# A change to a kernel

A Trainium2 kernel in raw Bass. Each change is traced through the code before it is run; then its result is given, and at the end why.

## The inputs

From the reference program:

~~~python
D_MODEL = 2048
BATCH = 1
SEQ = 512
DEPTH = 1
D_MIX = D_MODEL
D_LRU = D_MIX // 2
N_LRU_BLOCKS = 16
LRU_BLOCK = D_LRU // N_LRU_BLOCKS
CONV_WIDTH = 4
LRU_C = 8.0
D_ATT = D_MIX - D_LRU
ATT_HEAD_DIM = 128
N_ATT_HEADS = D_ATT // ATT_HEAD_DIM
Q_BLOCK = 128
D_FF = 4 * D_MODEL
N_MOD = 6
EPS = 1e-6
D_IN_PROJ = 2 * D_LRU + 3 * D_ATT + N_ATT_HEADS
kernel_name = "hymba_rglru_fox_sandwich_adaln"
_drawn_inputs = setup_inputs
def setup_inputs(seed: int = 0) -> dict:
    key = jax.random.key(seed)
    ks = jax.random.split(key, 24)
    L, D = DEPTH, D_MODEL
    nrm = jax.random.normal
    def gain(k, n):
        return 1.0 + 0.05 * nrm(k, (L, n), jnp.float32)
    a0 = jax.random.uniform(ks[12], (L, D_LRU), jnp.float32, minval=0.9, maxval=0.999)
    return {
        "x": nrm(ks[0], (BATCH, SEQ, D), jnp.float32),
        "c": nrm(ks[1], (BATCH, D), jnp.float32),
        "w_ada": 0.5 * nrm(ks[2], (L, D, N_MOD * D), jnp.float32) * D ** -0.5,
        "b_ada": 0.01 * nrm(ks[3], (L, N_MOD * D), jnp.float32),
        "g_pre_mix": gain(ks[4], D),
        "g_post_mix": gain(ks[5], D),
        "g_pre_mlp": gain(ks[6], D),
        "g_post_mlp": gain(ks[7], D),
        "w_in": nrm(ks[8], (L, D, D_IN_PROJ), jnp.float32) * D ** -0.5,
        "conv_w": nrm(ks[9], (L, CONV_WIDTH, D_LRU), jnp.float32) * CONV_WIDTH ** -0.5,
        "conv_b": 0.01 * nrm(ks[10], (L, D_LRU), jnp.float32),
        "w_rg": nrm(ks[11], (L, N_LRU_BLOCKS, LRU_BLOCK, LRU_BLOCK), jnp.float32) * LRU_BLOCK ** -0.5,
        "b_rg": 0.01 * nrm(ks[13], (L, D_LRU), jnp.float32),
        "w_ig": nrm(ks[14], (L, N_LRU_BLOCKS, LRU_BLOCK, LRU_BLOCK), jnp.float32) * LRU_BLOCK ** -0.5,
        "b_ig": 0.01 * nrm(ks[15], (L, D_LRU), jnp.float32),
        "lru_lambda": jnp.log(a0) - jnp.log1p(-a0),
        "b_forget": jax.random.uniform(ks[16], (L, N_ATT_HEADS), jnp.float32, minval=1.0, maxval=4.0),
        "g_lru_out": gain(ks[17], D_LRU),
        "g_att_out": gain(ks[18], D_ATT),
        "w_out": nrm(ks[19], (L, D_MIX, D), jnp.float32) * D_MIX ** -0.5,
        "w_ff1": nrm(ks[20], (L, D, D_FF), jnp.float32) * D ** -0.5,
        "w_ff2": nrm(ks[21], (L, D_FF, D), jnp.float32) * D_FF ** -0.5,
    }
def setup_inputs(seed=0):
    import zlib
    import numpy as np
    out = dict(_drawn_inputs(seed))
    spreads = {}
    factors = {'b_ada': 3.546,
     'g_pre_mix': 3.179,
     'g_post_mix': 3.594,
     'g_pre_mlp': 3.634,
     'g_post_mlp': 3.89,
     'conv_b': 8.0,
     'b_rg': 57.955,
     'b_ig': 48.554,
     'g_lru_out': 5.506,
     'g_att_out': 5.555}
    for name, (base, spread) in spreads.items():
        noise = np.random.default_rng([zlib.crc32(name.encode()), seed]).standard_normal(out[name].shape)
        drawn = base * np.exp(spread * noise) if base else spread * noise
        out[name] = __import__('jax').numpy.asarray(drawn.astype(out[name].dtype))
    for name, factor in factors.items():
        out[name] = (out[name] * factor).astype(out[name].dtype)
    return out
~~~

## The kernel

This version passes the check below. Parts that the changes do not touch are left out, as marked.

~~~python
from contextlib import ExitStack
import concourse.bass as bass
from concourse import mybir
F32 = mybir.dt.float32
F32R = mybir.dt.float32r
ALU = mybir.AluOpType
ACT = mybir.ActivationFunctionType
AX = mybir.AxisListType.X
P = 128
EPS = 1e-6
LRU_C = 8.0
MASKED = -1e30
RING = 4
COLS = 512
LAG = 3
def hybrid_layer(nc, x, c, w_ada, b_ada, g_pre_mix, g_post_mix, g_pre_mlp, g_post_mlp, w_in, conv_w, conv_b,
                 w_rg, b_rg, w_ig, b_ig, lru_lambda, b_forget, g_lru_out, g_att_out, w_out, w_ff1, w_ff2, out):
    S, D = x.shape[1], x.shape[2]
    D_LRU, D_ATT, D_FF = conv_b.shape[1], g_att_out.shape[1], w_ff1.shape[2]
    HEADS = b_forget.shape[1]
    DH = D_ATT // HEADS
# ... lines 22 to 24 left out
    NT = S // P
# ... lines 26 to 31 left out
    out2 = out.rearrange("b s d -> (b s) d")
# ... lines 33 to 35 left out
    for which, (_, j0, j1) in enumerate(PASSES):
# ... lines 37 to 59 left out
        main_pos[n] = len(stream)
        stream.append(("w", n))
        ada_of[n] = []
        for _ in range(ada_after(n)):
            a = len(ada_pos)
            ada_of[n].append(a)
            ada_pos[a] = len(stream)
            stream.append(("ada", a))
    POS_MLP = len(stream)
    assert len(ada_pos) == 16 * 8
    HALVES = KT
    PRODUCTS = 14
    W_BEFORE = [1, 1, 1, 1, 1, 1, 1, 1, 1, 1, 2, 2, 2, 0]
    W_MADE = {1: 2, 3: 3, 5: 4, 7: 5, 9: 6, 10: 7, 11: 8, 13: 9}
    assert sum(W_BEFORE) == HALVES
    A11, S_1, S_2, S_4, S_3, A12, A22 = range(7)
    SUM_OF = {1: 1, 2: 2, 4: 3, 6: 4}
    READS_BEFORE = [0, 1, 2, 3, 4, 6, 7]
# ... lines 78 to 83 stand in the diff
    COLUMNS = {cg: i for i, cg in enumerate((0, 1, 2, 3, 8, 9, 10, 11))}
    ROWS = {cg: i for i, cg in enumerate((4, 5, 6, 7, 12, 13, 14, 15))}
    def width(n):
        return 3 * P if n < U_LAST and FIRST_UNITS[n][0] is None else COLS
    def place(pos):
        return pos % RING, 16 * (pos // RING + 1)
    def unit(n):
        return (*place(main_pos[n]), n % RING)
    def lo_count(n):
        return n + 1
    with ExitStack() as ctx:
        def sb(name, shape, dt=F32):
            return ctx.enter_context(nc.sbuf_tensor(name, shape, dt))
        def sem(name):
            return ctx.enter_context(nc.semaphore(name))
        def overlay(*specs):
            with ExitStack() as phase:
                return [phase.enter_context(nc.sbuf_tensor(n, s, d)) for n, s, d in specs]
# ... lines 102 to 115 left out
        stat = sb("stat", [P, 96])
# ... lines 117 to 136 left out
        _, xr, yg, G1, xr2, x1diag, junk2, yq, _, w1_raw = overlay(
            ("pad4", [P, 64 * 256], F32), ("xr", [P, 2, D], F32), ("yg", [P, NT, D], F32), ("G1", [P, D], F32),
            ("xr2", [P, D], F32), ("x1diag", [P, NT, P], F32), ("junk2", [P, COLS], F32), ("yq", [P, 2, COLS], F32),
            ("pad8", [P, 416], F32), ("w1_raw", [P, 2, 2 * COLS], F32))
        x1r, G2, junk3, gated = overlay(("x1r", [P, NT, D], F32), ("G2", [P, D], F32), ("junk3", [P, 2, COLS], F32),
                                        ("gated", [P, 2, 2, COLS], F32))
# ... lines 143 to 148 left out
        y2 = yg
# ... lines 150 to 152 left out
        def tile_cols(rows, t, part):
            return rows[:, t, :].rearrange("p (s r c) -> p s r c", s=2, r=2)[:, :, part, :]
        def rest(t, r):
            return y2[:, t, LAST_COLS[2 + r] * COLS:(LAST_COLS[2 + r] + 1) * COLS]
# ... lines 157 to 165 left out
        x1_scr = nc.dram_tensor("x1_scratch", [S, D], F32, kind="Internal").ap()
# ... lines 167 to 205 left out
        mix_std, mix_sum, fin_sum = sem("mix_std"), sem("mix_sum"), sem("fin_sum")
        gw_zero = sem("gw_zero")
        xr_in = [sem(f"xr_in{t}") for t in range(NT)]
        x1_done, x1_ssq, x1_sum, x1_std, x1diag_ready, x1_stored = (
            sem(n) for n in ("x1_done", "x1_ssq", "x1_sum", "x1_std", "x1diag_ready", "x1_stored"))
        x1t_done, x1t_act, x1t_dve, rstd_spread, h2_hi_ready, h2_scaled, h2_lo_ready = (
            sem(n) for n in ("x1t_done", "x1t_act", "x1t_dve", "rstd_spread", "h2_hi_ready", "h2_scaled", "h2_lo_ready"))
        mix_tile, out_tile = sem("mix_tile"), sem("out_tile")
        w1_in = [sem(f"w1_in{i}") for i in range(2)]
        w2_in = [sem(f"w2_in{i}") for i in range(4)]
        w1_hi, w1_lo, w1_used = sem("w1_hi"), sem("w1_lo"), sem("w1_used")
        w1_first_lo = sem("w1_first_lo")
        first_half = sem("first_half")
        w2_sum, w2_hi, w2_lo, product_done, product_read = (
            sem(n) for n in ("w2_sum", "w2_hi", "w2_lo", "product_done", "product_read"))
        relu_done, u_done, u_sum, op_hi_ready, op_lo_ready = (
            sem(n) for n in ("relu_done", "u_done", "u_sum", "op_hi_ready", "op_lo_ready"))
        y2_zero, unit_done, y2_done = sem("y2_zero"), sem("unit_done"), sem("y2_done")
# ... lines 224 to 229 stand in the diff
        BY_ACT = [(0, 0), (0, 1), (0, 2), (0, 3), (2, 0), (2, 1), (2, 2), (3, 1), (3, 2), (1, 3), (3, 3)]
        BY_DVE = [(1, 0), (3, 0), (2, 3), (1, 1), (1, 2)]
        def turn_bank(t, g):
            if t % 2 == 0:
                return SET_P[g]
            return {(1, 3): SET_Q[1], (3, 3): SET_Q[0]}.get((t, g), SET_Q[g])
        def turned_wait(engine, t, g):
            if (t, g) in BY_ACT:
                engine.wait_ge(x1t_act, BY_ACT.index((t, g)) + 1)
            else:
                engine.wait_ge(x1t_dve, BY_DVE.index((t, g)) + 1)
        def turned_x1(t, g):
            return (x1T[:, 4 * g:4 * g + 4, t * P:(t + 1) * P], turn_bank(t, g)[:, :].rearrange("p (k n) -> p k n", n=P))
        def col(base, i=0, n=1):
            return vcol[:, base + i:base + i + n]
        w_ff23 = w_ff22.rearrange("(c f) n -> c f n", f=FF)
        def of(ck, per, n):
# ... lines 247 to 254 left out
        def _(sp):
# ... lines 256 to 259 left out
            def raw_done(kind, n):
                if kind == "ada":
                    sp.wait_ge(ada_used, n + 1)
                else:
                    sp.wait_ge(lo_ready, lo_count(n))
# ... lines 265 to 286 left out
            def load_w1(ck, j):
                sp.dma_start(w1_raw[:, j % 2].rearrange("p (k n) -> p k n", k=2),
                             w_ff12[j * 2 * P:(j + 1) * 2 * P, bass.ds(of(ck, FF, 0), FF)].rearrange("(k p) n -> p k n", p=P)
                             ).then_inc(w1_in[j % 2], 16)
            def load_w2(ck, r, which):
                half, side = ((0, 0), (0, 1), (1, 1), (1, 0))[which]
                c0 = side * (D // 2) + r * COLS
                sp.dma_start(raw[:, which].rearrange("p (k n) -> p k n", k=2),
                             w_ff23[bass.ds(of(ck, 1, 0), 1), half * 2 * P:(half + 1) * 2 * P, c0:c0 + COLS].rearrange("c (k p) n -> p (c k) n", p=P)
                             ).then_inc(w2_in[which], 16)
            def load_init(m):
                if m > 8:
                    sp.wait_ge(acc_first, m - 8)
                elif m:
                    sp.wait_ge(row_added, 16 * (m - 1) + 1)
                parts = ((D + m * 256, 0, 256), (m * 256, 256, 256)) if m < 8 else ((ADA_COL[m - 8], 0, COLS),)
                for c0, at, width in parts:
                    sp.dma_start(acc_init[0:1, at:at + width], b_ada[0:1, c0:c0 + width]).then_inc(init_in, 16)
            def load(pos):
# ... lines 306 to 310 left out
                if kind == "ada":
                    cg, r = divmod(n, 8)
                    src = w_ada2[:, ADA_COL[cg]:ADA_COL[cg] + COLS].rearrange("(p k) n -> p k n", p=P)[:, 2 * r:2 * r + 2]
                else:
                    src = source(n)
                cells = src.shape[1] * src.shape[2]
                dst = raw[:, slot, 0:cells].rearrange("p (k n) -> p k n", k=src.shape[1])
                sp.dma_start(dst, src).then_inc(raw_in[slot], 16)
            def start_quarter(j, q):
# ... lines 320 to 322 left out
                if i >= 4:
                    sp.wait_ge(row_added, 4 * (i - 3))
                for part, base in enumerate((D, 0)):
                    src = w_ada2[:, base + j * 256:base + (j + 1) * 256].rearrange("(p k) n -> p k n", p=P)
                    sp.dma_start(gst[q][:, :, part, :], src[:, 4 * q:4 * q + 4]).then_inc(gst_in[q], 16)
            for t in range(NT):
                sp.dma_start(x_tok[:, t], x2[t * P:(t + 1) * P, :]).then_inc(x_in[t], 16)
            sp.wait_ge(const_ready, 4)
# ... lines 331 to 339 left out
            sp.wait_ge(y_sum, 4)
# ... lines 341 to 345 left out
            for j in range(2, 8):
                sp.wait_ge(w1_lo, j - 1)
                load_w1((0, 0), j)
            for j in range(4):
                sp.wait_ge(w1_lo, 7 + j)
                load_w1((1, 0), j)
            sp.wait_ge(w2_sum, 1)
            load_w2((0, 0), 1, 0)
            def iteration(ck, w1_next=True):
                def w1_free(j):
                    sp.wait_ge(w1_lo, of((ck, 1), 8, j - 1))
                w1_free(4)
                load_w1((ck, 1), 4)
                sp.wait_ge(w2_sum, of((ck, 0), 8, 3))
                load_w2((ck, 0), 1, 2)
                sp.wait_ge(w2_lo, of((ck, 0), PRODUCTS, 5))
# ... lines 362 to 364 left out
                sp.wait_ge(w2_sum, of((ck, 0), 8, 4))
# ... lines 366 to 368 left out
                sp.wait_ge(w2_sum, of((ck, 0), 8, 5))
# ... lines 370 to 372 left out
                sp.wait_ge(w2_sum, of((ck, 0), 8, 7))
# ... lines 374 to 376 left out
                    load_w1((ck, 2), 0)
                sp.wait_ge(w2_lo, of((ck, 0), PRODUCTS, 12))
                load_w2((ck, 1), 0, 1)
                if w1_next:
                    w1_free(9)
                    load_w1((ck, 2), 1)
                sp.wait_ge(w2_sum, of((ck, 0), 8, 8))
                load_w2((ck, 1), 0, 3)
                if w1_next:
                    for j in (2, 3):
                        w1_free(8 + j)
                        load_w1((ck, 2), j)
                    sp.wait_ge(w2_sum, of((ck, 1), 8, 1))
                    load_w2((ck, 1), 1, 0)
            iteration(0)
            with sp.Fori(1, CHUNKS - 2) as ck:
                iteration(ck)
            iteration(CHUNKS - 2, w1_next=False)
# ... lines 395 to 406 stand in the diff
                pe.wait_ge(lo_ready, lo_count(n))
            def w_tile(slot, k, width=COLS):
                return (w_hi[:, slot, k * width:(k + 1) * width], w_lo[:, slot, k * width:(k + 1) * width])
            def feature_major(bank_of, w, act_hi, act_lo, kt, n_kt, blocks=range(4), first=0):
                hi, lo = w
                for m in blocks:
                    b, cols = bank_of[m], slice(m * P, (m + 1) * P)
                    pe.matmul(b[:, :], lo[:, cols], act_hi[:, kt, :], start=(kt == first), stop=False)
                    pe.matmul(b[:, :], hi[:, cols], act_lo[:, kt, :], start=False, stop=False)
                    last = pe.matmul(b[:, :], hi[:, cols], act_hi[:, kt, :], start=False, stop=(kt == n_kt - 1))
                return last
            def token_major(bank_of, w, act_hi, act_lo, kt, n_kt, tiles=range(NT)):
                hi, lo = w
                for t in tiles:
                    b, tok = bank_of[t], slice(t * P, (t + 1) * P)
                    pe.matmul(b[:, :], act_lo[:, kt, tok], hi, start=(kt == 0), stop=False)
                    pe.matmul(b[:, :], act_hi[:, kt, tok], lo, start=False, stop=False)
# ... lines 424 to 650 left out
            def turn_x1(t, g):
# ... lines 652 to 654 left out
                for k in range(4):
                    last = pe.transpose(turn_bank(t, g)[:, k * P:(k + 1) * P], yg[:, t, (4 * g + k) * P:(4 * g + k + 1) * P], ident[:, :])
# ... lines 657 to 778 left out
        def _(act):
            steps = [0]
            def step(ins):
                ins.then_inc(act_step, 1)
                steps[0] += 1
                act.wait_ge(act_step, steps[0])
            def hi_part(n):
# ... lines 786 to 790 left out
                act.activation(w_hi[:, s, cells], raw[:, slot, cells], ACT.Copy).then_inc(hi_ready, 1)
            act.dma_start(cc[:, 0, :], c.rearrange("b (p k) -> (b p) k", p=P)).then_inc(c_in, 16)
            act.wait_ge(c_in, 16)
            act.activation(cc[:, 1, :], cc[:, 0, :], ACT.Exp, scale=-1.0).then_inc(c_exp, 1)
            def row_rms(t):
# ... lines 796 to 798 left out
                act.activation(junk[:, :], x_tok[:, t], ACT.Square, accum_out=stat[:, XS + t:XS + t + 1]).then_inc(x_ssq, 1)
                act.wait_ge(x_ssq, t + 1)
                act.activation(stat[:, XR + t:XR + t + 1], stat[:, XS + t:XS + t + 1], ACT.Sqrt, bias=eps[:, :],
                               scale=1.0 / D).then_inc(x_std, 1)
            def copy_turned(t):
                for g in range(4):
                    act.wait_ge(xt_done, 4 * t + g + 1)
                    act.activation(xnT[:, 4 * g:4 * g + 4, t * P:(t + 1) * P],
                                   banks[4 * (t % 2) + g][:, :].rearrange("p (k n) -> p k n", n=P), ACT.Copy).then_inc(xt_copied, 1)
# ... lines 808 to 813 left out
            act.activation(vcol[:, :], banks[7][:, 0:112], ACT.Copy).then_inc(vcol_ready, 1)
            act.wait_ge(vcol_ready, 1)
            step(act.activation(lam[:, 0, :], col(LAMBDA, 0, CT), ACT.Abs))
            act.activation(lam[:, 1, :], lam[:, 0, :], ACT.Exp, scale=-1.0).then_inc(lam_exp, 1)
# ... lines 818 to 823 left out
            def spill(which):
# ... lines 825 to 828 left out
                for m in range(4):
                    act.activation(xnT[:, 4 * which + m, :], banks[m][:, :], ACT.Copy).then_inc(spilled, 1)
                act.wait_ge(spilled, 4 * (which + 1))
                act.dma_start(k_scr[kept].rearrange("m p n -> p m n"), xnT[:, kept, :]).then_inc(spill_stored, 16)
            for j in range(8):
# ... lines 834 to 841 left out
                for kt in (2 * j, 2 * j + 1):
                    act.activation(h_hi[:, kt, :], xnT[:, kt, :], ACT.Identity, bias=S1[:, kt:kt + 1],
                                   scale=A1[:, kt:kt + 1]).then_inc(h_hi_ready, 1)
            def copy_u(ch):
                act.activation(ut[:, ch, :], banks[ch][:, :], ACT.Copy).then_inc(u_copied, 1)
# ... lines 847 to 852 left out
            def decay(ch):
                act.wait_ge(kp_ready, 1)
                act.wait_ge(sig_done, 2 * ch + 1)
                act.activation(ut[:, ch, :], rg[:, ch, :], ACT.Tanh, scale=lam[:, 6, ch:ch + 1])
                step(act.activation(rg[:, ch, :], rg[:, ch, :], ACT.Exp, scale=lam[:, 7, ch:ch + 1]))
# ... lines 858 to 867 left out
            def exps(h):
                for e, i in enumerate((1, 0, 2, 3)):
                    act.wait_ge(neg_max, 4 * h + e + 1)
                    n_keys = (i + 1) * P
                    act.activation(LP[:, LP_AT[i]:LP_AT[i] + n_keys], LP[:, LP_AT[i]:LP_AT[i] + n_keys], ACT.Exp,
                                   bias=stat[:, NM + i:NM + i + 1], accum_out=stat[:, ES + i:ES + i + 1]).then_inc(exp_done, 1)
            for n in range(U_LAST, U_ATT + LAG):
                hi_part(n)
                if n == U_ATT:
                    act.wait_ge(unit_used, U_ATT - 4)
                    for ch in range(CT):
                        act.activation(yl_hi[:, ch, :], hs[:, ch, :], ACT.Copy, scale=col(G_LRU, ch)).then_inc(yl_hi_ready, 1)
# ... lines 880 to 902 left out
                if e == 30:
                    act.wait_ge(wf_in, 16)
                    act.wait_ge(wf_zero, 2)
                    act.activation(wf_hi[:, :, 0:HEADS], wf_raw[:, :, :], ACT.Copy).then_inc(wf_hi_ready, 1)
                for gi in (2, 3):
                    if done == U_PROJ + START[gi + 1]:
# ... lines 909 to 912 left out
                        for m in range(4):
                            act.activation(qT[:, 4 * (gi % 2) + m, :], banks[4 * (gi % 2) + m][:, :], ACT.Copy,
                                           scale=DH ** -0.5).then_inc(q_copied, 1)
                if e == START[6] + 3:
# ... lines 917 to 921 left out
                    step(act.activation(ut[0:HEADS, 1, :], ut[0:HEADS, 0, :], ACT.Abs))
                    act.activation(ut[0:HEADS, 2, :], ut[0:HEADS, 1, :], ACT.Exp, scale=-1.0).then_inc(f_exp, 1)
                if e == START[7] + 1:
                    act.wait_ge(row_done, 1)
                    act.activation(stat[:, RL:RL + NT], banks[2][:, 0:NT], ACT.Sqrt, bias=eps[:, :], scale=1.0 / D_LRU).then_inc(row_std, 1)
                for gi in (6, 7):
                    if done == U_PROJ + START[gi + 1]:
                        act.wait_ge(unit_used, done)
                        act.wait_ge(nf_stored, 16)
                        for t in range(NT):
                            act.activation(vv[:, t, (gi - 6) * COLS:(gi - 5) * COLS], banks[(4, 0)[gi - 6] + t][:, :],
                                           ACT.Copy).then_inc(v_copied, 1)
            def copy_pt(h):
                if h:
                    act.wait_ge(pv_done, h)
                for e, (b, c0, width, dst) in enumerate(((banks[6], 0, 2 * P, PT_AT[2]), (banks[5], 0, 4 * P, PT_AT[1]),
                                                         (banks[4], 0, 4 * P, PT_AT[0]))):
                    act.wait_ge(pt_done, 3 * h + e + 1)
                    act.activation(PT[:, dst:dst + width], b[:, c0:c0 + width], ACT.Copy).then_inc(pt_copied, 1)
            def head_out(h):
# ... lines 942 to 947 left out
                act.activation(ya_hi[:, h, :], banks[7][:, :], ACT.Copy, scale=col(G_ATT, h)).then_inc(ya_hi_ready, 1)
            def copy_half(bank_of, dst):
                for t in range(NT):
                    act.activation(dst(t), bank_of[t][:, :], ACT.Copy, scale=stat[:, RL + t:RL + t + 1]).then_inc(half_copied, 1)
# ... lines 952 to 964 left out
            def square_y(r, t):
# ... lines 966 to 969 left out
                act.activation(junk2[:, :], yg[:, t, g * COLS:(g + 1) * COLS], ACT.Square,
                               accum_out=stat[:, YS + 4 * t + g:YS + 4 * t + g + 1]).then_inc(y_sq, 1)
            def mix_evacuation(r):
                g, half = REST[r]
                cols = slice(g * COLS, (g + 1) * COLS)
                if half == 0:
                    act.wait_ge(unit_used, U_OUT + 4 * r + 4)
                    copy_half(SET_P, lambda t: yg[:, t, cols])
# ... lines 978 to 980 left out
            for n in range(U_OUT + LAG, U_MLP):
                hi_part(n)
                done = n - LAG + 1 - U_OUT
                if done == 3:
                    act.wait_ge(row_done, 2)
                    act.activation(stat[:, RA:RA + NT], banks[4][:, 0:NT], ACT.Sqrt, bias=eps[:, :], scale=1.0 / D_ATT).then_inc(row_std, 1)
                if done and done % 4 == 0:
                    mix_evacuation(done // 4 - 1)
            def mix_root(t):
                act.wait_ge(mix_sum, t + 1)
                act.activation(stat[:, YR + t:YR + t + 1], stat[:, YR + t:YR + t + 1], ACT.Sqrt, bias=eps[:, :],
                               scale=1.0 / D).then_inc(mix_std, 1)
            def square_x1(t, half):
                act.wait_ge(x1_done, 4 * t + 2 * half + 2)
                act.wait_ge(x1_ssq, 2 * t + half)
                act.activation(junk_x1[:, 0:D // 2], yg[:, t, half * (D // 2):(half + 1) * (D // 2)], ACT.Square,
                               accum_out=stat[:, X1H + 2 * t + half:X1H + 2 * t + half + 1]).then_inc(x1_ssq, 1)
            def x1_root(t):
                act.wait_ge(x1_sum, t + 1)
                act.activation(stat[:, X1S + t:X1S + t + 1], stat[:, X1S + t:X1S + t + 1], ACT.Sqrt, bias=eps[:, :],
                               scale=1.0 / D).then_inc(x1_std, 1)
            def copy_turned_x1(t, g):
                act.wait_ge(x1t_done, TURNED.index((t, g)) + 1)
                dst, src = turned_x1(t, g)
                act.activation(dst, src, ACT.Copy).then_inc(x1t_act, 1)
# ... lines 1006 to 1008 left out
            def w1_high(ck, j, first=False):
# ... lines 1010 to 1014 left out
                act.activation(w_hi[:, 2 + j % 2], w1_raw[:, j % 2], ACT.Copy).then_inc(w1_hi, 1)
# ... lines 1016 to 1032 left out
            def w2_high(ck, n, first=False):
                r, i = divmod(n, 7)
                if i in SUM_OF:
                    act.wait_ge(w2_sum, of(ck, 8, 4 * r + SUM_OF[i]))
                    src = raw[:, 1] if i == 4 else w2_x
                else:
                    which = {0: 0, 3: 2, 5: 3}[i]
                    act.wait_ge(w2_in[which], of(ck, 32, 16 * (r + 1)))
                    src = raw[:, which]
# ... lines 1042 to 1045 left out
                act.activation(w_hi[:, n % 2], src, ACT.Copy).then_inc(w2_hi, 1)
# ... lines 1047 to 1058 left out
            def operand_high(ck, i, first=False):
# ... lines 1060 to 1065 left out
                src = s_tmp[:, :, :] if i in (S_1, S_2, S_4) else u_block(i)
                act.activation(op_hi[:, i], src, ACT.Copy).then_inc(op_hi_ready, 1)
# ... lines 1068 to 1094 left out
            def last_high(e):
# ... lines 1096 to 1103 left out
                act.activation(w_hi[:, (2, 3, 0, 1)[e % 4]], raw[:, which], ACT.Copy).then_inc(w2_hi, 1)
# ... lines 1105 to 1121 left out
            def last_operand_high(i, src):
                act.wait_ge(product_done, LAST * PRODUCTS + (8 + i - PRODUCTS))
                act.activation(op_hi[:, i], src, ACT.Copy).then_inc(op_hi_ready, 1)
# ... lines 1125 to 1133 left out
            act.wait_ge(u_done, 2 * CHUNKS)
            last_operand_high(A12, u_block(A12))
            last_operand_high(A22, u_block(A22))
            for e in range(2, 4):
                last_high(e)
            def final_square(g, t):
                act.wait_ge(y2_done, 2 * g + t // 2 + 1)
                if g or t:
                    act.wait_ge(f_ssq, 4 * g + t)
                cols = slice(LAST_COLS[g] * COLS, (LAST_COLS[g] + 1) * COLS)
                act.activation(junk3[:, 0, :], y2[:, t, cols], ACT.Square,
                               accum_out=stat[:, FS + 4 * t + g:FS + 4 * t + g + 1]).then_inc(f_ssq, 1)
            last_high(4)
            last_high(5)
            for t in range(NT):
                final_square(0, t)
            last_high(6)
# ... lines 1151 to 1163 stand in the diff
        def _(dve):
            steps = [0]
            def step(ins):
                ins.then_inc(dve_step, 1)
                steps[0] += 1
                dve.wait_ge(dve_step, steps[0])
            def lo_part(n):
                slot, _, s = unit(n)
                dve.wait_ge(hi_ready, n + 1)
                cells = slice(0, 2 * width(n))
                dve.tensor_tensor(w_lo[:, s, cells], raw[:, slot, cells], w_hi[:, s, cells].bitcast(F32), ALU.subtract).then_inc(lo_ready, 1)
            def log1p_part(e, d, s, s2, q):
                step(dve.tensor_scalar(d, e, 2.0, None, ALU.add))
                step(dve.reciprocal(d, d))
                step(dve.tensor_tensor(s, e, d, ALU.mult))
                step(dve.tensor_tensor(s2, s, s, ALU.mult))
                step(dve.tensor_scalar(q, s2, 1.0 / 17, None, ALU.mult))
                for k in range(7, 0, -1):
                    step(dve.scalar_tensor_tensor(q, q, 1.0 / (2 * k + 1), s2, ALU.add, ALU.mult))
                step(dve.scalar_tensor_tensor(q, q, 1.0, s, ALU.add, ALU.mult))
            dve.wait_ge(c_exp, 1)
            step(dve.tensor_scalar(cc[:, 1, :], cc[:, 1, :], 1.0, None, ALU.add))
            step(dve.reciprocal(cc[:, 1, :], cc[:, 1, :]))
            step(dve.tensor_tensor(cc[:, 2, :], cc[:, 0, :], cc[:, 1, :], ALU.mult))
            def weigh_rows(m, k0, rows, used, count):
                a = acc[:, m % 2, :]
                for r, row in enumerate(rows):
# ... lines 1191 to 1194 left out
                    ins = dve.scalar_tensor_tensor(a, row, cc[:, 2, k:k + 1], a if k else acc_init[:, :], ALU.mult, ALU.add)
# ... lines 1196 to 1201 left out
                    else:
                        step(ins)
            def start_sums(j, q):
                dve.wait_ge(gst_in[q], 32 * (j + 1))
                even, odd = acc[:, j % 2, :], acc_odd[:, :]
                for r in range(4):
                    k, row = 4 * q + r, gst[q][:, r].rearrange("p a b -> p (a b)")
                    c_k = cc[:, 2, k:k + 1]
                    if k == 0:
# ... lines 1211 to 1213 left out
                        ins = dve.scalar_tensor_tensor(even, row, c_k, acc_init[:, :], ALU.mult, ALU.add)
# ... lines 1215 to 1218 left out
                    else:
                        dve.wait_ge(row_added, 16 * j + k - 1)
                        a = odd if k % 2 else even
                        ins = dve.scalar_tensor_tensor(a, row, c_k, a, ALU.mult, ALU.add)
                    ins.then_inc(row_added, 1)
                if q == 3:
                    dve.wait_ge(row_added, 16 * (j + 1))
                    dve.tensor_tensor(even, even, odd, ALU.add).then_inc(sums_added, 1)
# ... lines 1227 to 1231 left out
            def take_start(j):
                dve.wait_ge(acc_read, j + 1)
                step(dve.scalar_tensor_tensor(A1[:, 2 * j:2 * j + 2], banks[7][:, 0:2], 1.0, col(G_PRE_MIX, 2 * j, 2), ALU.add, ALU.mult))
                dve.tensor_copy(S1[:, 2 * j:2 * j + 2], banks[7][:, 2:4]).then_inc(mod_read, 1)
            def take_columns(cg, bank):
# ... lines 1237 to 1239 left out
                if i < 4:
                    step(dve.tensor_reduce(mod[:, :], by_block, AX, ALU.add))
                    dve.scalar_tensor_tensor(A2[:, 4 * i:4 * i + 4], mod[:, :], 1.0, col(G_PRE_MLP, 4 * i, 4),
                                             ALU.add, ALU.mult).then_inc(mod_read, 1)
                else:
                    dve.tensor_reduce(S2[:, 4 * i - 16:4 * i - 12], by_block, AX, ALU.add).then_inc(mod_read, 1)
# ... lines 1246 to 1253 left out
            for t in range(NT):
                dve.wait_ge(x_std, t + 1)
                step(dve.reciprocal(stat[:, XR + t:XR + t + 1], stat[:, XR + t:XR + t + 1]))
                dve.tensor_scalar(x_tok[:, t, :], x_tok[:, t, :], stat[:, XR + t:XR + t + 1], None, ALU.mult).then_inc(x_scaled, 1)
            def h_whole(kt):
                dve.wait_ge(mod_read, kt // 2 + 1)
                dve.tensor_scalar(h_sum_of(kt), xnT[:, kt, :], A1[:, kt:kt + 1], S1[:, kt:kt + 1],
                                  ALU.mult, ALU.add).then_inc(h_sum, 1)
# ... lines 1262 to 1280 left out
            step(dve.tensor_scalar(lam[:, 2, :], col(LAMBDA, 0, CT), -1.0, 0.0, ALU.mult, ALU.max))
            step(dve.scalar_tensor_tensor(lam[:, 3, :], lam[:, 5, :], 2.0, lam[:, 2, :], ALU.mult, ALU.add))
            step(dve.tensor_scalar(lam[:, 6, :], lam[:, 3, :], LRU_C, None, ALU.mult))
            dve.tensor_scalar(lam[:, 7, :], lam[:, 3, :], -LRU_C, None, ALU.mult).then_inc(kp_ready, 1)
            def conv(ch):
                dve.wait_ge(u_copied, ch + 1)
                o = hs[:, ch, :]
                step(dve.tensor_scalar(o, ut[:, ch, :], col(CONVW, 8 * (CW - 1) + ch), col(CONVB, ch), ALU.mult, ALU.add))
                for d in range(1, CW):
                    ins = dve.scalar_tensor_tensor(o[:, d:], ut[:, ch, 0:S - d], col(CONVW, 8 * (CW - 1 - d) + ch), o[:, d:],
                                                   ALU.mult, ALU.add)
                    if d < CW - 1:
                        step(ins)
                    else:
                        ins.then_inc(conv_done, 1)
            def one_minus_square(ch):
                dve.wait_ge(decay_ready, ch + 1)
                dve.scalar_tensor_tensor(ut[:, ch, :], a_sq[:, ch % 2, :], 1.0, ut[:, ch, :], ALU.add, ALU.mult).then_inc(m_ready, 1)
            def recurrence(ch):
# ... lines 1300 to 1303 left out
                dve.tensor_tensor_scan(hs[:, ch, :], rg[:, ch, :], ig[:, ch, :], 0.0, ALU.mult, ALU.add).then_inc(scan_done, 1)
# ... lines 1305 to 1308 left out
            def forget():
# ... lines 1310 to 1312 left out
                step(dve.tensor_scalar(t(3), t(0), -1.0, 0.0, ALU.mult, ALU.max))
                step(dve.scalar_tensor_tensor(t(4), t(6), 2.0, t(3), ALU.mult, ALU.add))
                step(dve.memset(t(5), 1.0))
                dve.tensor_tensor_scan(t(7), t(5), t(4), 0.0, ALU.mult, ALU.add).then_inc(nf_ready, 1)
            def add_keys(gi):
                dve.wait_ge(unit_used, U_PROJ + START[gi + 1])
                dve.wait_ge(kt_in, 16)
                for m in range(4):
                    k = kT[:, 4 * (gi % 2) + m, :]
                    dve.tensor_tensor(k, k, banks[4 * (gi % 2) + m][:, :], ALU.add).then_inc(k_copied, 1)
# ... lines 1323 to 1327 left out
            def softmax_rows(h):
                dve.wait_ge(nf_in[h % 2], 16 * (h // 2 + 1))
                dve.wait_ge(nfm_ready, h + 1)
                for e, i in enumerate((1, 0, 2, 3)):
# ... lines 1332 to 1338 left out
                    if i:
                        dve.scalar_tensor_tensor(L[:, 0:i * P], nF[:, h % 2, 0:i * P], nF0, b[:, c0:c0 + i * P], ALU.subtract, ALU.add)
                    step(dve.scalar_tensor_tensor(L[:, i * P:], nFm[:, i * P:(i + 1) * P], nF0, b[:, c0 + i * P:c0 + (i + 1) * P],
                                                  ALU.subtract, ALU.add))
                    dve.tensor_reduce(stat[:, NM + i:NM + i + 1], L, AX, ALU.max, negate=True).then_inc(neg_max, 1)
                dve.wait_ge(exp_done, 4 * (h + 1))
                step(dve.reciprocal(stat[:, ES:ES + NT], stat[:, ES:ES + NT]))
                for i in range(NT):
                    L = LP[:, LP_AT[i]:LP_AT[i] + (i + 1) * P]
                    dve.tensor_scalar(L, L, stat[:, ES + i:ES + i + 1], None, ALU.mult).then_inc(prob_ready, 1)
            for n in range(U_LAST, U_ATT + LAG):
# ... lines 1350 to 1381 left out
                if e == START[7] + 2:
                    dve.wait_ge(row_std, 1)
                    dve.reciprocal(stat[:, RL:RL + NT], stat[:, RL:RL + NT]).then_inc(row_ready, 1)
# ... lines 1385 to 1396 left out
            def sum_y(r, t):
                g = REST[r][0]
                cols = slice(g * COLS, (g + 1) * COLS)
                dve.scalar_tensor_tensor(yg[:, t, cols], (SET_P, SET_Q)[r % 2][t][:, :], stat[:, RA + t:RA + t + 1],
                                         yacc[:, t, g, :] if g < 2 else yg[:, t, cols], ALU.mult, ALU.add).then_inc(y_sum, 1)
            def gate_y(r, t):
# ... lines 1403 to 1406 left out
                dve.tensor_tensor(yg[:, t, cols], yg[:, t, cols], G1[:, cols], ALU.mult).then_inc(y_gated, 1)
            for n in range(U_OUT + LAG, U_MLP):
# ... lines 1409 to 1412 left out
                if done == 3:
                    take_columns(10, banks[5])
                    dve.wait_ge(row_std, 2)
                    step(dve.reciprocal(stat[:, RA:RA + NT], stat[:, RA:RA + NT]))
# ... lines 1417 to 1433 left out
            def gate_last(t):
                cols = slice(REST[last][0] * COLS, (REST[last][0] + 1) * COLS)
                dve.wait_ge(y_sum, 12 + t + 1)
                dve.tensor_tensor(yq[:, t % 2, :], yg[:, t, cols], G1[:, cols], ALU.mult).then_inc(y_gated, 1)
            def sum_x1(t):
                dve.wait_ge(x1_ssq, 2 * t + 2)
                dve.tensor_tensor(stat[:, X1S + t:X1S + t + 1], stat[:, X1H + 2 * t:X1H + 2 * t + 1],
                                  stat[:, X1H + 2 * t + 1:X1H + 2 * t + 2], ALU.add).then_inc(x1_sum, 1)
            def x1_diagonal(t):
                dve.wait_ge(x1_std, t + 1)
                step(dve.reciprocal(stat[:, X1R_ + t:X1R_ + t + 1], stat[:, X1S + t:X1S + t + 1]))
                dve.tensor_scalar(x1diag[:, t, :], ident[:, :], stat[:, X1R_ + t:X1R_ + t + 1], None, ALU.mult).then_inc(x1diag_ready, 1)
            def copy_turned_x1(t, g):
                dve.wait_ge(x1t_done, TURNED.index((t, g)) + 1)
                dst, src = turned_x1(t, g)
                dve.tensor_copy(dst, src).then_inc(x1t_dve, 1)
            dve.wait_ge(g1_in, 16)
            for t in range(NT):
# ... lines 1452 to 1457 left out
                dve.tensor_reduce(stat[:, YR + t:YR + t + 1], stat[:, YS + 4 * t:YS + 4 * t + 4], AX, ALU.add).then_inc(mix_sum, 1)
                dve.wait_ge(mix_std, t + 1)
                step(dve.reciprocal(stat[:, YR + t:YR + t + 1], stat[:, YR + t:YR + t + 1]))
                dve.wait_ge(xr_in[t], 16)
                dve.wait_ge(y_gated, 12 + t + 1)
                src = xr2[:, :] if t == 2 else xr[:, t % 2, :]
                for g in range(4):
                    cols = slice(g * COLS, (g + 1) * COLS)
                    dve.scalar_tensor_tensor(yg[:, t, cols], yq[:, t % 2, :] if g == REST[last][0] else yg[:, t, cols],
                                             stat[:, YR + t:YR + t + 1], src[:, cols], ALU.mult, ALU.add).then_inc(x1_done, 1)
# ... lines 1468 to 1473 left out
            def first_low(k):
                dve.wait_ge(w1_hi, 1)
                part = slice(k * COLS, (k + 1) * COLS)
                dve.tensor_tensor(w_lo[:, 2, part], w1_raw[:, 0, part], w_hi[:, 2, part].bitcast(F32),
# ... lines 1478 to 1490 left out
            def modulated_low(kt):
                dve.wait_ge(h2_hi_ready, kt + 1)
                dve.scalar_tensor_tensor(h_lo[:, kt, :], x1T[:, kt, :], S2[:, kt:kt + 1], h_hi[:, kt, :].bitcast(F32),
                                         ALU.add, ALU.subtract).then_inc(h2_lo_ready, 1)
            def w2_low(ck, n):
                i = n % 7
                src = {0: raw[:, 0], 3: raw[:, 2], 4: raw[:, 1], 5: raw[:, 3]}.get(i, w2_x)
                dve.wait_ge(w2_hi, of(ck, PRODUCTS, n + 1))
                s = n % 2
                dve.tensor_tensor(w_lo[:, s], src, w_hi[:, s].bitcast(F32), ALU.subtract).then_inc(w2_lo, 1)
            def w2_total(ck, n, first=False):
# ... lines 1502 to 1504 left out
                if i == 1:
                    for which in (0, 1):
                        dve.wait_ge(w2_in[which], of(ck, 32, 16 * (r + 1)))
                    ins = dve.tensor_tensor(w2_x, raw[:, 1], raw[:, 0], ALU.subtract)
                elif i == 2:
                    dve.wait_ge(w2_in[2], of(ck, 32, 16 * (r + 1)))
                    ins = dve.tensor_tensor(w2_x, raw[:, 2], w2_x, ALU.subtract)
                elif i == 4:
                    ins = dve.tensor_tensor(raw[:, 1], raw[:, 2], raw[:, 1], ALU.subtract)
                else:
                    dve.wait_ge(w2_in[3], of(ck, 32, 16 * (r + 1)))
                    ins = dve.tensor_tensor(w2_x, w2_x, raw[:, 3], ALU.subtract)
                ins.then_inc(w2_sum, 1)
            def operand_low(ck, i):
                dve.wait_ge(op_hi_ready, of(ck, 7, i + 1))
                src = s_tmp[:, :, :] if i in (S_1, S_2, S_4) else u_block(i)
                dve.tensor_tensor(op_lo[:, i], src, op_hi[:, i].bitcast(F32), ALU.subtract).then_inc(op_lo_ready, 1)
            def operand_total(ck, i):
# ... lines 1523 to 1525 left out
                if i == S_1:
                    dve.wait_ge(u_done, of(ck, 2, 2))
                    ins = dve.tensor_tensor(s, u_raw[:, 0:2, 256:512], u_block(A22), ALU.add)
                elif i == S_2:
                    ins = dve.tensor_tensor(s, s, u_block(A11), ALU.subtract)
                elif i == S_4:
                    ins = dve.tensor_tensor(s, u_block(A12), s, ALU.subtract)
                else:
                    ins = dve.tensor_tensor(u_block(A11), u_block(A11), u_raw[:, 0:2, 256:512], ALU.subtract)
# ... lines 1535 to 1537 left out
            def read_product(ck, n, first=False):
# ... lines 1539 to 1545 left out
                for th, side in TARGETS[i]:
                    c0 = side * (D // 2) + r * COLS
                    y = y2[:, 2 * th:2 * th + 2, c0:c0 + COLS]
                    dve.tensor_tensor(y, y, pairs[2 + (i + r) % 2][:, :, :],
                                      ALU.subtract if i == 6 else ALU.add).then_inc(product_read, 1)
# ... lines 1551 to 1554 left out
            def last_operand_low(e, i, src):
                dve.wait_ge(op_hi_ready, LAST * 7 + e + 1)
                dve.tensor_tensor(op_lo[:, i], src, op_hi[:, i].bitcast(F32), ALU.subtract).then_inc(op_lo_ready, 1)
# ... lines 1558 to 1583 left out
            def gate_out(g, t):
                dve.wait_ge(f_ssq, 4 * g + t + 1)
                cols = slice(LAST_COLS[g] * COLS, (LAST_COLS[g] + 1) * COLS)
                dve.tensor_tensor(y2[:, t, cols], y2[:, t, cols], G2[:, cols], ALU.mult).then_inc(y2_gated, 1)
# ... lines 1588 to 1616 left out
            def add_out(g):
                dve.wait_ge(unit_done, 2 * g + 2)
                cols = slice(LAST_COLS[g] * COLS, (LAST_COLS[g] + 1) * COLS)
                for th in range(2):
                    y = y2[:, 2 * th:2 * th + 2, cols]
                    dve.tensor_tensor(y, y, pairs[g % 2 * 2 + th][:, :, :], ALU.add).then_inc(y2_done, 1)
            last_operand_low(2, A12, u_block(A12))
            last_operand_low(3, A22, u_block(A22))
            for e in range(1, 6):
                last_low(e)
            dve.wait_ge(product_read, LAST * 16)
            add_out(0)
            last_low(6)
            last_low(7)
            dve.wait_ge(g2_in, 16)
            for t in range(NT):
                gate_out(0, t)
            add_out(1)
            for t in range(NT):
                gate_out(1, t)
            def close_rest(t, r):
                dve.wait_ge(out_tile, 2 * t + r + 1)
                dve.tensor_tensor(rest(t, r), rest(t, r), pairs[t][:, r, :], ALU.add).then_inc(y2_done, 1)
                dve.wait_ge(y2_done, 4 + 2 * t + r + 1)
                cols = slice(LAST_COLS[2 + r] * COLS, (LAST_COLS[2 + r] + 1) * COLS)
# ... lines 1642 to 1649 stand in the diff
                src = (tile_cols(y2, t, 0), gated[:, t % 2])[part]
# ... lines 1651 to 1667 stand in the diff
            pool.memset(causal[:, :], 0.0).then_inc(pool_step, 1)
            pool.wait_ge(pool_step, 2)
            pool.affine_select(out=ident[:, :], in_=ident[:, :], compare_op=ALU.not_equal, fill=1.0, base=0,
                               pattern=[[-1, P]], channel_multiplier=1).then_inc(const_ready, 1)
            pool.memset(ones[:, :], 1.0).then_inc(const_ready, 1)
            pool.memset(eps[:, :], EPS).then_inc(const_ready, 1)
            pool.memset(acc_init[:, :], 0.0).then_inc(const_ready, 1)
            pool.affine_select(out=causal[:, :], in_=causal[:, :], compare_op=ALU.is_ge, fill=MASKED, base=0,
                               pattern=[[-1, P]], channel_multiplier=1).then_inc(pool_step, 1)
            for row, v, tall in ((G_PRE_MIX, g_pre_mix, KT), (G_PRE_MLP, g_pre_mlp, KT), (CONVB, conv_b, CT), (B_RG, b_rg, CT),
                                 (B_IG, b_ig, CT), (LAMBDA, lru_lambda, CT), (G_LRU, g_lru_out, CT), (G_ATT, g_att_out, CT)):
                pool.dma_start(vrow[row:row + tall, :], v.rearrange("l (r n) -> (l r) n", n=P)).then_inc(vec_in, 16)
            pool.dma_start(vrow[CONVW:CONVW + CW * CT, :], conv_w.rearrange("l w (r n) -> (l w r) n", n=P)).then_inc(vec_in, 16)
            pool.dma_start(bf[:, :], b_forget.rearrange("l h -> h l")).then_inc(bf_in, 16)
            pool.dma_start(wf_raw[:, :, :], w_in2[:, 2 * D_LRU + 3 * D_ATT:].rearrange("(k p) n -> p k n", p=P)).then_inc(wf_in, 16)
            pool.wait_ge(x_scaled, NT)
            pool.memset(wrg[:, :, :], 0.0).then_inc(gw_zero, 1)
# ... lines 1685 to 1688 left out
            for ch in range(CT):
# ... lines 1690 to 1692 left out
                else:
# ... lines 1694 to 1696 left out
                    pool.tensor_tensor(ssq[:, :], ssq[:, :], sq[:, :], ALU.add).then_inc(ssq_done, 1)
# ... lines 1698 to 1705 left out
            def mask_nf(h):
# ... lines 1707 to 1709 left out
                pool.tensor_tensor(nFm[:, :].rearrange("p (i k) -> p i k", k=P), nF[:, h % 2, :].rearrange("p (i k) -> p i k", k=P),
                                   causal[:, :].unsqueeze(1).to_broadcast([P, NT, P]), ALU.add).then_inc(nfm_ready, 1)
# ... lines 1712 to 1734 left out
            def add_head(h):
# ... lines 1736 to 1739 left out
                else:
                    pool.wait_ge(att_ssq, h)
                    pool.tensor_tensor(ssq[:, :], ssq[:, :], g_row[:, :], ALU.add).then_inc(att_ssq, 1)
# ... lines 1743 to 1750 left out
            add_head(HEADS - 1)
            def load_x(t):
                dst = xr2[:, :] if t == 2 else xr[:, t % 2, :]
                pool.dma_start(dst, x2[t * P:(t + 1) * P, :]).then_inc(xr_in[t], 16)
            pool.wait_ge(att_ssq, HEADS)
            load_gain(4)
            pool.wait_ge(pv_done, HEADS)
            pool.dma_start(G1[:, :], gate_scr[0:1, :].to_broadcast([P, D])).then_inc(g1_in, 16)
            load_x(2)
            store_gate(4)
            load_gain(5)
            pool.wait_ge(y_sum, 8)
            load_x(0)
            load_x(1)
            store_gate(5)
            load_gain(6)
            store_gate(6)
# ... lines 1768 to 1774 stand in the diff
            pool.wait_ge(x1t_done, len(TURNED))
            pool.wait_ge(h2_lo_ready, KT)
            pool.memset(y2[:, :, :], 0.0).then_inc(y2_zero, 1)
            store_gate(7)
# ... lines 1779 to 1786 stand in the diff
def kernel(**inputs):
    import numpy as _np
    import concourse.bacc as _bacc
    from concourse import mybir as _mybir
    from concourse.bass_utils import run_bass_kernel_spmd as _run
    nc = _bacc.Bacc("TRN2", target_bir_lowering=False, num_devices=1)
    arrays, args = {}, []
    for name in _INS:
        a = _np.ascontiguousarray(inputs[name])
        arrays[f"in_{name}_dram"] = a
        args.append(nc.dram_tensor(f"in_{name}_dram", a.shape, _mybir.dt.from_np(a.dtype), kind="ExternalInput").ap())
    shape = tuple(inputs["x"].shape)
    args.append(nc.dram_tensor("out_0_dram", shape, _mybir.dt.float32, kind="ExternalOutput").ap())
    hybrid_layer(nc, *args)
    r = _run(nc, [arrays], core_ids=[0])
    return r.results[0]["out_0_dram"]
~~~

## The check

Each version is built for the chip and then run in the instruction-level simulator with its race detector on. The run must end, and the outputs must be finite and agree with the reference within bounds. A version can fail by a data race, a semaphore race, a deadlock, NaN or inf, wrong values, a read of memory that it has not written, or a refusal by the build. The simulator fills memory that was never written with NaN and refuses most reads of bytes that still belong to an earlier tile.

## Change 1, to the kernel above

~~~diff
--- before.py
+++ after.py
@@ -78,6 +78,7 @@
     LAST = CHUNKS - 1
     LAST_ORDER = (0, 3, 1, 2)
     LAST_COLS = (0, 2, 1, 3)
+    BY_SUM = 3
     SUMS_AT = {14: 0, 20: 1, 26: 2, 28: 3, 33: 4, 36: 5, 40: 6, 45: 7, 52: 8, 57: 9}
     SUMS_IN = {0: 0, 1: 4, 2: 0, 3: 1, 4: 4, 5: 5, 6: 0, 7: 1, 8: 5, 9: 7}
     ADA_COL = [base * D + g * COLS for base in (4, 2, 3, 5) for g in range(4)]
@@ -224,6 +225,7 @@
         gate_stored, g1_in, g2_in = sem("gate_stored"), sem("g1_in"), sem("g2_in")
         x1r_in = sem("x1r_in")
         f_ssq, y2_gated, fin_std, out_ready, stored = (sem(n) for n in ("f_ssq", "y2_gated", "fin_std", "out_ready", "stored"))
+        out_scaled = sem("out_scaled")
         XS, XR, RL, RA, YS, YR, X1S, X1R_, FS, FR, NM, ES, X1H = 0, 4, 8, 12, 16, 32, 40, 44, 48, 64, 72, 80, 84
         TURNED = [(0, 0), (0, 1), (0, 2), (0, 3), (1, 0), (1, 1), (1, 2), (2, 0), (2, 1), (2, 2), (2, 3), (3, 0),
                   (3, 1), (3, 2), (1, 3), (3, 3)]
@@ -395,12 +397,12 @@
             for e, which in enumerate(LAST_ORDER):
                 sp.wait_ge(w2_lo, LAST * PRODUCTS + e + 1)
                 load_w2((LAST, 0), 1, which)
-            for t in range(NT):
+            for t in range(BY_SUM, NT):
                 for part in range(2):
-                    sp.wait_ge(out_ready, 2 * t + part + 1)
+                    sp.wait_ge(out_ready, 2 * (t - BY_SUM) + part + 1)
                     dst = out2[t * P:(t + 1) * P, :].rearrange("p (s r c) -> p s r c", s=2, r=2)[:, :, part, :]
                     sp.dma_start(dst, tile_cols(x1r, t, part)).then_inc(stored, 16)
-            sp.wait_ge(stored, 16 * 2 * NT)
+            sp.wait_ge(stored, 16 * (BY_SUM + 2 * (NT - BY_SUM)))
         @block.tensor
         def _(pe):
             def unit_ready(n):
@@ -1151,13 +1153,22 @@
             last_high(7)
             for t in range(NT):
                 final_square(1, t)
+            def scale_out(t):
+                act.wait_ge(fin_sum, 2 * t + 2)
+                act.wait_ge(y2_gated, 8 + 2 * t + 2)
+                for part in range(2):
+                    src = (tile_cols(y2, t, 0), gated[:, t % 2])[part]
+                    act.activation(tile_cols(x1r, t, part), src, ACT.Copy,
+                                   scale=stat[:, FR + t:FR + t + 1]).then_inc(out_scaled, 1)
             for t in range(NT):
                 for r in range(2):
                     act.wait_ge(y2_done, 4 + 2 * t + r + 1)
                     act.wait_ge(f_ssq, 8 + 2 * t + r)
                     act.activation(junk3[:, 0, :], rest(t, r), ACT.Square,
                                    accum_out=stat[:, FS + 4 * t + 2 + r:FS + 4 * t + 3 + r]).then_inc(f_ssq, 1)
-                act.wait_ge(fin_sum, t + 1)
+                    if t and not r:
+                        scale_out(t - 1)
+                act.wait_ge(fin_sum, 2 * t + 1)
                 act.activation(stat[:, FR + t:FR + t + 1], stat[:, FR + t:FR + t + 1], ACT.Sqrt, bias=eps[:, :],
                                scale=1.0 / D).then_inc(fin_std, 1)
         @block.vector
@@ -1642,8 +1653,7 @@
                 dve.tensor_tensor(gated[:, t % 2, r, :], rest(t, r), G2[:, cols], ALU.mult).then_inc(y2_gated, 1)
             def scale_known(t):
                 dve.wait_ge(fin_std, t + 1)
-                step(dve.reciprocal(stat[:, FR + t:FR + t + 1], stat[:, FR + t:FR + t + 1]))
-                dve.wait_ge(x1r_in, 16 * NT)
+                dve.reciprocal(stat[:, FR + t:FR + t + 1], stat[:, FR + t:FR + t + 1]).then_inc(fin_sum, 1)
             def finish(t, part):
                 dve.wait_ge(y2_gated, (t + 5, 8 + 2 * t + 2)[part])
                 out_cols = tile_cols(x1r, t, part)
@@ -1651,17 +1661,20 @@
                 dve.scalar_tensor_tensor(out_cols, src, stat[:, FR + t:FR + t + 1], out_cols,
                                          ALU.mult, ALU.add).then_inc(out_ready, 1)
             for t in range(NT):
+                if t >= 2:
+                    dve.wait_ge(out_scaled, 2 * (t - 1))
                 close_rest(t, 0)
                 if t:
                     scale_known(t - 1)
-                    finish(t - 1, 0)
-                    finish(t - 1, 1)
                 close_rest(t, 1)
                 dve.wait_ge(f_ssq, 8 + 2 * t + 2)
                 dve.tensor_reduce(stat[:, FR + t:FR + t + 1], stat[:, FS + 4 * t:FS + 4 * t + 4], AX, ALU.add).then_inc(fin_sum, 1)
             scale_known(NT - 1)
-            finish(NT - 1, 0)
-            finish(NT - 1, 1)
+            dve.wait_ge(fin_sum, 2 * NT)
+            dve.wait_ge(x1r_in, 16 * (NT - BY_SUM))
+            for t in range(BY_SUM, NT):
+                finish(t, 0)
+                finish(t, 1)
         @block.gpsimd
         def _(pool):
             pool.memset(ident[:, :], 0.0).then_inc(pool_step, 1)
@@ -1768,7 +1781,7 @@
             load_gain(7)
             for t in range(NT):
                 pool.wait_ge(x1_done, 4 * (t + 1))
-                pool.dma_start(x1_scr[t * P:(t + 1) * P, :], yg[:, t, :]).then_inc(x1_stored, 16)
+                pool.dma_start((out2 if t < BY_SUM else x1_scr)[t * P:(t + 1) * P, :], yg[:, t, :]).then_inc(x1_stored, 16)
                 if t == 1:
                     load_x(3)
             pool.wait_ge(x1_stored, 16 * NT)
@@ -1779,8 +1792,11 @@
             pool.wait_ge(gate_stored, 16 * 8)
             pool.wait_ge(w1_used, 8 * CHUNKS)
             pool.dma_start(G2[:, :], gate_scr[1:2, :].to_broadcast([P, D])).then_inc(g2_in, 16)
-            for t in range(NT):
+            for t in range(BY_SUM, NT):
                 pool.dma_start(x1r[:, t, :], x1_scr[t * P:(t + 1) * P, :]).then_inc(x1r_in, 16)
+            for t in range(BY_SUM):
+                pool.wait_ge(out_scaled, 2 * (t + 1))
+                pool.dma_start(out2[t * P:(t + 1) * P, :], x1r[:, t, :], accum_op=ALU.add).then_inc(stored, 16)
     return nc
 _INS = ['x', 'c', 'w_ada', 'b_ada', 'g_pre_mix', 'g_post_mix', 'g_pre_mlp', 'g_post_mlp', 'w_in', 'conv_w', 'conv_b',
         'w_rg', 'b_rg', 'w_ig', 'b_ig', 'lru_lambda', 'b_forget', 'g_lru_out', 'g_att_out', 'w_out', 'w_ff1', 'w_ff2']
~~~

### Trace

1. Hunks in order.
- `BY_SUM = 3` is a new constant.
- `out_scaled` is a new semaphore.
- SP stores only t=3 and waits `stored` for 16*(3+2)=80.
- ScalarE gains `scale_out(t)`: it reads y2, `gated` and stat FR, writes x1r[t], and waits `fin_sum` and `y2_gated`. The root's wait becomes `fin_sum` 2t+1.
- `scale_known` now increments `fin_sum` and drops the `x1r_in` wait.
- The VectorE tail waits on `out_scaled`, and `finish` runs only for t=3.
- Pool stores x1 tiles 0..2 into `out2` and tile 3 into `x1_scr`.
- Pool loads only x1r[3], then issues three accumulating DMAs from x1r[0..2] into `out2`.

2. `fin_sum` by hand. VectorE t=0: `close_rest(0,0)`, `close_rest(0,1)`, reduce gives 1. t=1: `close_rest(1,0)`, reciprocal of FR+0 gives 2, `close_rest(1,1)`, reduce gives 3. t=2: reciprocal 4, reduce 5. t=3: reciprocal 6, reduce 7. The tail reciprocal gives 8. ScalarE roots wait 1, 3, 5, 7, each the reduce of its own t. `scale_out` for 0, 1, 2 waits 2, 4, 6, each the reciprocal of its own t. Can another increment meet a wait early? All eight come from VectorE, whose queue the Trainium skill (PSUM page) describes as strict FIFO, and the values follow program order, so none can.

3. Same-engine hazards on stat FR. The removed `step` around the reciprocal protected the scalar operand of `finish`. Now `finish(3, ...)` is preceded by `dve.wait_ge(fin_sum, 2 * NT)`, which is 8, the tail reciprocal's completion. The Trainium skill (VectorE page) warns that a [P,1] statistic used as the next scalar is stale without such a semaphore; here the semaphore is present. ScalarE reads FR+t as `scale` only after `fin_sum` 2t+2. The reciprocal reads the root only after `fin_std` t+1. No reader is left uncovered.

4. Deadlock question: ScalarE calls `scale_out(t-1)` between its r=0 and r=1 squares, while VectorE waits on `out_scaled`.
- ScalarE t=0: squares at `y2_done` 5 and 6, root at `fin_sum` 1, `fin_std` 1.
- ScalarE t=1: square at `y2_done` 7, from `close_rest(1,0)`. `scale_out(0)` needs `fin_sum` 2, which VectorE gives right after `close_rest(1,0)` with `fin_std` 1. It needs `y2_gated` 10: eight from `gate_out` plus two of t=0. `out_scaled` reaches 2. Then the r=1 square and the root at 3.
- VectorE t=2 waits `out_scaled` 2, already reachable without t=2 work, then `close_rest(2,0)` and `scale_known(1)` with `fin_std` 2.
- ScalarE t=2: `scale_out(1)` needs `fin_sum` 4 and `y2_gated` 12, both available. `out_scaled` 4.
- VectorE t=3 waits 4, then `close_rest(3,0)` gives `y2_done` 11 and `scale_known(2)` gives `fin_sum` 6. ScalarE t=3 does `scale_out(2)` with `y2_gated` 14, then the r=1 square (`f_ssq` 16), then the root at 7.
The VectorE wait for `f_ssq` 8+2t+2 stands after the reciprocal that `scale_out` needs, so there is no cycle.

5. Reuse of `gated`, two slots. `close_rest(2,0)` writes gated[:,0,0], last read by `scale_out(0)` part 1. `out_scaled` 2 means both parts are complete, since ScalarE is in order and its total at that time is two. `close_rest(3,0)` writes slot 1 after `out_scaled` 4, when `scale_out(1)` is complete. Slot 0 is then not rewritten, so `scale_out(2)` is safe. `finish(3,1)` reads slot 1 and waits `y2_gated` 8+6+2=16, the full total.

6. Column placement. `tile_cols` part 0 takes blocks r=0 for s=0,1, that is blocks 0 and 2; these are LAST_COLS[0] and [1], gated by `gate_out`. Part 1 takes blocks 1 and 3, and gated[:, t%2, r] holds LAST_COLS[2+r] = 1, 3. Shapes are [P,2,512] on both sides. ScalarE reads and writes SBUF in fp32 with a [P,1] scale, a scale that `copy_half` also uses, on a PSUM source. All of x1r[t], 2048 columns, is written before `out_scaled` 2(t+1).

7. Does ScalarE write x1r[0..2] while older bytes of that overlay are live? The first x1r write used to be a Pool DMA after `pool.wait_ge(w1_used, 8 * CHUNKS)`. The overlay's base neighbours are left out. `scale_out` follows `y2_gated`, whose increments follow `dve.wait_ge(g2_in, 16)`, and the G2 DMA is issued after that same `w1_used` wait. Whatever Pool had waited for is thus ordered before ScalarE's writes. No DMA still writes x1r[0..2], since the load loop is `range(BY_SUM, NT)`. The load of x1r[3] touches other bytes, and `x1r_in` 16 is exactly its one DMA.

8. DRAM. Pool writes out2 rows 0..383 from yg after `x1_done` 4(t+1), and rows 384..511 of `x1_scr`. Each increments `x1_stored`; `pool.wait_ge(x1_stored, 16 * NT)` is 64, so all four have landed. The later accumulate reads and rewrites rows 0..383. The Trainium skill (DMA page) says an accumulate beside another access of the same bytes loses data unless the earlier semaphore is awaited; the full-count wait does that. The three accumulates touch disjoint rows, each element once, and SP writes only rows 384..511. `x1_scr` rows 0..383 have no printed reader. The yg bytes are zeroed for y2 only after the same wait.

9. Legality of the accumulate: it is issued from Pool, which is SWDGE, where the skill places accumulation. Dtypes are equal, so no cast. A row has 2048 fp32, equal to and not above the stated CCE element maximum of 2048. The source x1r[t] waits on `out_scaled` 2(t+1), so issuing follows completed writes, and nothing overwrites it.

10. `stored`: Pool adds 3*16=48, SP adds 2*16=32, total 80. SP's single wait is for 80, the whole sum, so no subset can meet it, though two queues share the semaphore. Whether the builder objects to SWDGE and HWDGE increments on one semaphore, the Trainium skill does not say beyond advising a dedicated semaphore for DMA; the count itself is unambiguous. SP waits on `out_ready` for 1 and 2, matching `finish(3,0)` and `finish(3,1)`.

11. Arithmetic. Tiles 0..2: out = x1 + (y2*G2)*FR, the product rounded on ScalarE and added by the DMA; tile 3 uses the old formula. The rounding is of fp32 size. All four tiles are covered, since `scale_out` runs for t-1 = 0, 1, 2.

12. Weighing: counts, slots and DRAM ordering all agree. The riskiest new access is the accumulate into `out2` over the x1 rows stored earlier, closed by `pool.wait_ge(x1_stored, 16 * NT)` and `pool.wait_ge(out_scaled, 2 * (t + 1))`. The residual doubt is the semaphore shared by two DMA kinds. The forecast is that the version passes.

Verdict before the run: it passes the check (chance of passing: 85 in 100).

### Result

The version failed with a semaphore race.

~~~text
SemaphoreRace: SP (I-925) increments semaphore 252:stored from 48 to 64 and is not ordered after Pool (I-10623)'s wait for it >= 48, which can be met by Pool (I-10605) (incremented it to 16), Pool (I-10607) (incremented it to 32), Pool (I-10609) (incremented it to 48) and also by Pool (I-10607) (incremented it to 32), Pool (I-10609) (incremented it to 48) and this update: on hardware the wait may pass after either.
~~~

## Trying a fix

The message sets SP's increment of `stored` from 48 to 64 against a Pool wait for 48. Pool's increments 16, 32 and 48 are its three accumulating DMAs into `out2`. No printed Pool line waits for `stored`, and I-10623 comes after the last of them, so it is likely a closing wait that the build adds for Pool's own DMAs. The new line with `accum_op=ALU.add` put those on the semaphore that SP's two stores of tile 3 also raise. Two Pool increments and one of SP's make 48 as well, and nothing orders SP after that wait or the three increments. A repair must give Pool's sums a count that only Pool raises. `x1_stored` serves: Pool has waited for its 64 before these DMAs, and no further semaphore is needed. SP then awaits both totals.

~~~diff
--- before.py
+++ after.py
@@ -403,5 +403,6 @@
                     dst = out2[t * P:(t + 1) * P, :].rearrange("p (s r c) -> p s r c", s=2, r=2)[:, :, part, :]
                     sp.dma_start(dst, tile_cols(x1r, t, part)).then_inc(stored, 16)
-            sp.wait_ge(stored, 16 * (BY_SUM + 2 * (NT - BY_SUM)))
+            sp.wait_ge(stored, 16 * 2 * (NT - BY_SUM))
+            sp.wait_ge(x1_stored, 16 * (NT + BY_SUM))
         @block.tensor
         def _(pe):
@@ -1797,5 +1798,5 @@
             for t in range(BY_SUM):
                 pool.wait_ge(out_scaled, 2 * (t + 1))
-                pool.dma_start(out2[t * P:(t + 1) * P, :], x1r[:, t, :], accum_op=ALU.add).then_inc(stored, 16)
+                pool.dma_start(out2[t * P:(t + 1) * P, :], x1r[:, t, :], accum_op=ALU.add).then_inc(x1_stored, 16)
     return nc
 _INS = ['x', 'c', 'w_ada', 'b_ada', 'g_pre_mix', 'g_post_mix', 'g_pre_mlp', 'g_post_mlp', 'w_in', 'conv_w', 'conv_b',
~~~

`stored` is now raised by SP alone, to 32, and `x1_stored` by Pool alone, to 64 and then 112. The three late increments are ordered after Pool's wait for 64, so they cannot meet it early, and waits for 48, 32 or 112 on the old mixture are gone. SP still ends only after all five output DMAs. The remaining risk is a fault in the accumulated values that the race hid, or a left-out use of `x1_stored`; both look small. Chance of passing: 90 in 100.

The patched version passed the check.

The run confirms that the semaphore race is gone and the outputs agree; the patched version was not run on a chip. The patch cures the fault: in the printed lines `stored` is raised by SP alone and `x1_stored` by Pool alone. It adds no wait before any of the three sums and keeps the whole change. That Pool's closing wait comes from the build is still inferred, and neither hunk was tested alone. The waits known on the old mixture were Pool's for 48 and SP's for 80; 32 and 112 are the waits of the patch.

## Why change 1 failed

The rule that decides the case: an increment that a wait did not count is safe when it is ordered after the wait, or after the increments that the wait counted. SP's store of tile 3 is ordered after neither. Before the change only SP raised `stored`, by eight stores to 128, so no Pool DMA shared it and Pool had no share to wait for.

On a chip the Pool wait could pass early. In the failing version SP's wait for 80 is still the whole sum, so the printed code does not end before all has landed. What the unprinted wait guards is not shown, so harm is unclear (not run).

The trace in hindsight. Step 10 had the right place and closed it wrongly. It added 48 and 32 to 80 and said of "SP's single wait" that "no subset can meet it, though two queues share the semaphore". That holds for SP's wait only; it was assumed that no other wait on `stored` exists in the built program. The printed code showed the warning sign: Pool ends on three DMAs with `.then_inc(stored, 16)` and no printed wait on `stored`, while SP, unordered against them, increments the same semaphore.

The step took from the Trainium skill only the advice of a dedicated semaphore. Its DMA page goes further: DMAs in flight that share one semaphore can satisfy a partial count early, and it asks for one semaphore per in-flight slot. Step 12 kept the sharing only as a residual doubt, and its "counts, slots and DRAM ordering all agree" fails for Pool's count of 48. Of the deciding steps, 2 (`fin_sum`), 4 (the waits between ScalarE and VectorE) and 8 (`x1_stored` at 64) hold, and the patched version builds on the last.

To carry over. When a change makes DMAs from a second queue increment a semaphore that another queue's DMAs already use, check each queue's partial count as well as the grand total, and allow for a drain wait on one queue's own share that the source does not print. The race of the message does not arise where each increment that a wait does not count is ordered after that wait or after the increments that it counts.
